# A change to a kernel

A Trainium2 kernel in raw Bass. Each change is traced through the code before it is run; then its result is given, and at the end why.

## The inputs

From the reference program:

~~~python
D_MODEL = 1024
BATCH = 1
SEQ = 1024
DEPTH = 1
CHUNK = 64
PLE_DIM = 256
NORM_EPS = 1e-6
NEG_INF = -1e30
GLA_HEADS = 4
GLA_DK = 128
GLA_DV = 256
GLA_GATE_RANK = 16
GLA_GATE_TEMP = 16.0
SWA_Q_HEADS = 16
SWA_KV_HEADS = 4
SWA_GROUP = SWA_Q_HEADS // SWA_KV_HEADS
SWA_HEAD_DIM = 64
SWA_WINDOW = 128
SWA_WINDOW_CHUNKS = SWA_WINDOW // CHUNK
PEER_HEADS = 8
PEER_NKEYS = 128
PEER_EXPERTS = PEER_NKEYS * PEER_NKEYS
PEER_QDIM = 256
PEER_HALF = PEER_QDIM // 2
PEER_TOPK = 16
PEER_TOKEN_BLOCK = 128
IN_SIZES = (GLA_HEADS * GLA_DK, GLA_HEADS * GLA_DK, GLA_HEADS * GLA_DV, GLA_HEADS * GLA_DV, GLA_GATE_RANK,
            SWA_Q_HEADS * SWA_HEAD_DIM, SWA_KV_HEADS * SWA_HEAD_DIM, SWA_KV_HEADS * SWA_HEAD_DIM)
IN_OFFSETS = tuple(sum(IN_SIZES[:i + 1]) for i in range(len(IN_SIZES) - 1))
IN_WIDTH = sum(IN_SIZES)
kernel_name = 'hybrid_gla_swa_peer_block'
_drawn_inputs = setup_inputs
def setup_inputs(seed: int = 0) -> dict:
    key = jax.random.key(seed)
    ks = jax.random.split(key, 24)
    f32 = jnp.float32
    L = DEPTH
    D = D_MODEL
    def nrm(k, shape, scale):
        return jax.random.normal(k, shape, f32) * scale
    def gain(k, shape):
        return 1.0 + 0.02 * jax.random.normal(k, shape, f32)
    return {
        'x': nrm(ks[0], (BATCH, SEQ, D), 1.0),
        'p': nrm(ks[1], (DEPTH, BATCH, SEQ, PLE_DIM), 1.0),
        'norm_mix': gain(ks[2], (L, D)),
        'w_in': nrm(ks[3], (L, D, IN_WIDTH), D ** -0.5),
        'w_gla_a2': nrm(ks[4], (L, GLA_GATE_RANK, GLA_HEADS * GLA_DK), GLA_GATE_RANK ** -0.5),
        'b_gla_a': 1.0 + nrm(ks[5], (L, GLA_HEADS * GLA_DK), 0.1),
        'gla_onorm': gain(ks[6], (L, GLA_DV)),
        'swa_sinks': nrm(ks[7], (L, SWA_Q_HEADS), 0.5),
        'w_gla_out': nrm(ks[8], (L, GLA_HEADS * GLA_DV, D), (GLA_HEADS * GLA_DV) ** -0.5),
        'w_swa_out': nrm(ks[9], (L, SWA_Q_HEADS * SWA_HEAD_DIM, D), (SWA_Q_HEADS * SWA_HEAD_DIM) ** -0.5),
        'w_branch_gate': nrm(ks[10], (L, D, 2 * D), D ** -0.5),
        'b_branch_gate': nrm(ks[11], (L, 2 * D), 0.02),
        'w_out': nrm(ks[12], (L, D, D), D ** -0.5),
        'norm_ffn': gain(ks[13], (L, D)),
        'peer_wq': nrm(ks[14], (L, D, PEER_HEADS * PEER_QDIM), D ** -0.5),
        'peer_subkeys': nrm(ks[15], (L, 2, PEER_NKEYS, PEER_HALF), PEER_HALF ** -0.5),
        'peer_u': nrm(ks[16], (L, PEER_EXPERTS, D), D ** -0.5),
        'peer_v': nrm(ks[17], (L, PEER_EXPERTS, D), 0.2),
        'norm_ple': gain(ks[18], (L, D)),
        'w_ple_gate': nrm(ks[19], (L, D, D), D ** -0.5),
        'w_ple_proj': nrm(ks[20], (L, PLE_DIM, D), PLE_DIM ** -0.5),
        'norm_final': gain(ks[21], (D,)),
    }
def setup_inputs(seed=0):
    import zlib
    import numpy as np
    out = dict(_drawn_inputs(seed))
    spreads = {}
    factors = {'norm_mix': 3.431,
     'b_gla_a': 2.963,
     'gla_onorm': 16.121,
     'swa_sinks': 64.0,
     'b_branch_gate': 8.0,
     'norm_ffn': 34.016,
     'norm_ple': 64.0,
     'norm_final': 7.544}
    for name, (base, spread) in spreads.items():
        noise = np.random.default_rng([zlib.crc32(name.encode()), seed]).standard_normal(out[name].shape)
        drawn = base * np.exp(spread * noise) if base else spread * noise
        out[name] = __import__('jax').numpy.asarray(drawn.astype(out[name].dtype))
    for name, factor in factors.items():
        out[name] = (out[name] * factor).astype(out[name].dtype)
    return out
~~~

## The kernel

This version passes the check below. Parts that the changes do not touch are left out, as marked.

~~~python
from contextlib import ExitStack
import numpy as np
import concourse.bass as bass
from concourse import mybir
ALU = mybir.AluOpType
ACT = mybir.ActivationFunctionType
AX = mybir.AxisListType
F32 = mybir.dt.float32
U32 = mybir.dt.uint32
P = 128
D = 1024
KT = D // P
SEQ = 1024
NTILE = SEQ // P
CHUNK = 64
EPS = 1e-6
GH, GDK, GDV, GRANK, GTEMP = 4, 128, 256, 16, 16.0
QH, KVH, HD = 16, 4, 64
GROUP = QH // KVH
BAND = 3 * CHUNK
FAR = 1e33
NH, NK, TOPK = 8, 128, 16
NHEAD = NTILE * NH
LOW = -3.0e38
SEGS = (1, 2, 2, 2, 1)
NSEG = len(SEGS)
TT = max(SEGS)
SEG = TT * P
AT = [sum(SEGS[:s]) for s in range(NSEG)]
PW = 256
RS = 3
US, VS, DS = 6, 8, 3
TK = 11
STEPS = TOPK // 2
VLAG = STEPS + 1
UEND = NHEAD * STEPS
VEND = UEND + VLAG
AHEAD = 2 * STEPS
HOSTED = {2: 0, 3: 1, 4: 2}
TAIL = ["T0", "T1", "pg0", "pg1", "pg2", "pg3", "pp", "T2"]
def front_names(s):
    two = SEGS[s] == 2
    names = ["nx", "hT0", "hT1", "ga", "gk0", "gk1", "la", "gv0", "gv1", "gv2", "gv3", "gq0", "gq1", "u0",
             "gr0", "gr1", "gr2", "gr3", "o0", "sk", "sv", "t0"]
    names += ["sq0", "o1", "sq1", "sq2", "t1", "sq3"] if two else ["sq0", "sq1", "sq2", "sq3"]
    names += TAIL if s in HOSTED else []
    if two:
        names += ["lg0", "bgg0", "ex0", "bgg1", "lg1", "glo0", "va0", "ex1", "bgg2", "lg2", "glo1", "va1", "ex2",
                  "bgg3", "lg3", "glo2", "va2", "ex3", "glo3", "va3"]
    else:
        names += ["lg0", "bgg0", "ex0", "bgg1", "lg1", "glo0", "va0", "ex1", "bgg2", "glo1", "va1", "bgg3", "glo2",
                  "glo3"]
    names += ["bgs0", "bgs1", "bgs2", "bgs3", "swo0", "swo1", "swo2", "swo3", "wo0", "wo1", "wo2", "wo3",
              "rt", "hb0", "hb1"]
    return names + [f"wq{j}" for j in range(NH + 1)]
PIECES = ([f"{w}{c}" for w, n in (("gk", 2), ("gv", 4), ("gq", 2), ("gr", 4)) for c in range(n)] + ["sk", "sv"]
          + [f"{w}{c}" for w, n in (("sq", 4), ("bgg", 4), ("glo", 4), ("bgs", 4), ("swo", 4), ("wo", 4), ("wq", NH),
                                    ("pg", 4)) for c in range(n)] + ["pp"])
BEHIND = {"hT0": "nx", "la": "ga", "u0": "la", "o0": "u0", "t0": "o0", "o1": "t0", "t1": "o1", "T1": "T0", "T2": "pp",
          "wo0": "swo3", "rt": "wo3", "hb0": "rt"}
BEHIND.update({f"ex{b}": f"lg{b}" for b in range(4)})
BEHIND.update({f"va{b}": f"ex{b}" for b in range(4)})
def plan():
    found = []
    for s in range(NSEG):
        names = [(HOSTED[s] if n in TAIL else s, n) for n in front_names(s)]
        last = [n for _, n in names].index("wq1")
        due = UEND // NTILE * AT[s] - AHEAD - 2
        begin = found[-1][0] + 1 if found else due - last
        at = {}
        for i, (of, n) in enumerate(names):
            step = begin + i * (due - begin) // last if i <= last else due + i - last
            step = max([step, *list(at.values())[-1:], at.get(BEHIND.get(n), step - 1) + 1])
            at[n] = step
            found.append((step, of, n))
    for s in (NSEG - 2, NSEG - 1):
        begin = UEND // NTILE * (AT[s] + SEGS[s]) + VLAG
        found += [(begin + i, s, n) for i, n in enumerate(TAIL)]
    return found
PLAN = plan()
FIRST, LAST = PLAN[0][0], PLAN[-1][0] + 1
STEP_OF = {(s, n): at for at, s, n in PLAN}
AT_STEP = {}
for _at, _s, _n in PLAN:
    AT_STEP.setdefault(_at, []).append((_s, _n))
def bank_uses(s, n):
    tt = SEGS[s]
    if n in ("hT0", "hT1", "hb0", "hb1", "t0", "t1"):
        return 2
    if n in ("ga", "la"):
        return 1 + tt
    if n == "T1":
        return 4
    if n == "pp":
        return 2 * tt
    if n[:2] == "va":
        return 6
    if n[:2] == "wq":
        return 2 - (n == "wq0") - (n == f"wq{NH}")
    return 1 if n in PIECES else 0
USES_END, _n = {}, 0
for _, _s, _name in PLAN:
    _n += bank_uses(_s, _name)
    USES_END[_s, _name] = _n
def has_vector_part(s, n):
    if n[:2] == "wq":
        return n != "wq0"
    return n in ("nx", "ga", "la", "u0", "o0", "o1", "T0", "pp", "T2", "wo3", "rt") or (
        n == "t0" and SEGS[s] == 2) or n[:2] in ("lg", "ex") or n[:3] in ("glo", "swo")
VEC_ORDER, _n = {}, 0
for _, _s, _name in PLAN:
    if has_vector_part(_s, _name):
        _n += 1
        VEC_ORDER[_s, _name] = _n
LOADS = [((s, n), n, USES_END[s, n] - (1 if n[:2] == "wq" and n != "wq0" else 0)) for _, s, n in PLAN if n in PIECES]
BATCHES = [sum(2 * t for t in SEGS[:s]) for s in range(NSEG + 1)]
def seg_of(i):
    return max(s for s in range(NSEG) if AT[s] <= i)
class Count:
    def __init__(self):
        self.n = 0
    def next(self):
        self.n += 1
        return self.n
def build(nc, a, out):
    with ExitStack() as ctx:
        def sb(name, shape, dt=F32):
            return ctx.enter_context(nc.sbuf_tensor(name, shape, dt))
        def ps(name, shape):
            return ctx.enter_context(nc.psum_tensor(name, shape, F32))
        def sem(name):
            return ctx.enter_context(nc.semaphore(name))
        def dram(name, shape):
            return nc.dram_tensor(name, shape, F32, kind="Internal").ap()
        x1_d = dram("x1_d", (NTILE, P, D))
        ident = sb("ident", [P, P])
        tri = sb("tri", [P, P])
        chunk_of = sb("chunk_of", [P, 2])
        dist = sb("dist", [P, 2, BAND])
        iota16 = sb("iota16", [P, TOPK])
        g_mix = sb("g_mix", [P, KT])
        g_ple = sb("g_ple", [P, KT])
        g_on = sb("g_on", [P, 2])
        b_bg = sb("b_bg", [P, 2 * KT])
        sinks = sb("sinks", [P, QH])
        g_ffn = sb("g_ffn", [P, D])
        wga = sb("wga", [P, KT, GRANK])
        wa2 = sb("wa2", [GRANK + 1, GH * GDK])
        subk = sb("subk", [P, 2, NK])
        eps = sb("eps", [P, 1])
        slab = sb("slab", [P, RS, KT * PW])
        hT = sb("hT", [P, KT, SEG])
        rX = sb("rX", [P, 2048])
        rA = sb("rA", [P, 2048])
        rB = sb("rB", [P, 2048])
        rC = sb("rC", [P, 2048])
        rD = sb("rD", [P, 2048])
        rE = sb("rE", [P, 2048])
        xs = rX[:].rearrange("p (t n) -> p t n", t=TT)
        sl = rX[:, 0:2 * GROUP * BAND].rearrange("p (j n) -> p j n", n=BAND)
        gv = rA[:].rearrange("p (t n) -> p t n", t=TT)
        sqT = rA[:].rearrange("p (f n) -> p f n", f=8)
        yswp = rA[:].rearrange("p (f n) -> p f n", f=8)
        gr = rB[:].rearrange("p (t n) -> p t n", t=TT)
        yswT = rB[:].rearrange("p (f n) -> p f n", f=8)
        ysc = rB[:, 0:1024].rearrange("p (b t n) -> p b t n", b=2, t=TT)
        yglT = rC[:].rearrange("p (f n) -> p f n", f=8)
        h2 = rC[:].rearrange("p (t n) -> p t n", t=TT)
        gqT = rD[:, 0:1024].rearrange("p (h n) -> p h n", h=GH)
        kdec = rD[:, 1024:2048].rearrange("p (t n) -> p t n", t=TT)
        mT = rD[:].rearrange("p (f n) -> p f n", f=8)
        pq = rD[:, 0:1024].rearrange("p (b f n) -> p b f n", b=2, f=2)
        loga = rE[:, 0:1024].rearrange("p (t n) -> p t n", t=TT)
        zs = rE[:, 1024:2048].rearrange("p (t n) -> p t n", t=TT)
        gates = rE[:].rearrange("p (f n) -> p f n", f=8)
        tgate = rX[:].rearrange("p (t n) -> p t n", t=TT)
        thT = rE[:].rearrange("p (f n) -> p f n", f=8)
        g_fin = rE[:, 1024:2048]
        tpT = rD[:, 0:512].rearrange("p (k n) -> p k n", k=2)
        skT = sb("skT", [P, 2, CHUNK + SEG])
        sv = sb("sv", [P, TT + 1, KVH * HD])
        aT = sb("aT", [GRANK + 1, SEG])
        dec = sb("dec", [P, GH, 2 * TT])
        state = sb("state", [P, 2, GH, GDV])
        stat_x = sb("stat_x", [P, 3, TT])
        stat_h = sb("stat_h", [P, 2, 3, TT])
        stat_t = sb("stat_t", [P, 3, 2 * TT])
        gstat = sb("gstat", [P, 3, GH])
        otok = sb("otok", [P, GH * GDV])
        yglp = otok[:].rearrange("p (b f n) -> p b f n", b=2, f=2)
        probs = sb("probs", [P, 2 * GROUP, 256])
        junk = probs[:, :, CHUNK:CHUNK + P]
        pT = sb("pT", [P, GROUP, 2, P])
        ths = [pT[:].rearrange("p j b n -> p (j b) n"), probs[:, :, CHUNK:CHUNK + P]]
        sm = sb("sm", [P, 5, 2 * GROUP])
        tX = sb("tX", [P, TT, D])
        ubuf = sb("ubuf", [P, US, D])
        vbuf = sb("vbuf", [P, VS, D])
        hbuf = sb("hbuf", [P, 2, D])
        acc = sb("acc", [P, D])
        diag = sb("diag", [P, DS, P])
        vals = sb("vals", [P, 2, NH, 2, TOPK])
        lidx = sb("lidx", [P, 2, NH, 2, TOPK], U32)
        lidf = sb("lidf", [P, 2, TOPK])
        tv = sb("tv", [P, TOPK])
        negmax = sb("negmax", [P, 1])
        pos = sb("pos", [P, TOPK], U32)
        posi = sb("posi", [P, 2, TOPK], U32)
        posf = sb("posf", [P, 2, TOPK])
        hot = sb("hot", [P, 2, TOPK, TOPK])
        cand = hot[:, 0].rearrange("p i j -> p (i j)")
        picked = sb("picked", [P, 2, TOPK])
        idx = sb("idx", [P, 4, TOPK], U32)
        gexp = sb("gexp", [P, 4, TOPK])
        gsum = sb("gsum", [P, 4, 1])
        ginv = sb("ginv", [P, 2, 1])
        dots = sb("dots", [P, 3, TOPK])
        bank = ps("bank", [P, 2, 512])
        wide = ps("wide", [P, 4, 512])
        ysum = ps("ysum", [P, 2, 512])
        const_in = sem("const_in")
        setup = sem("setup")
        x_in = sem("x_in")
        xres_in = sem("xres_in")
        slab_in = [sem(f"slab_in{i}") for i in range(RS)]
        bank_full = sem("bank_full")
        emptied = sem("emptied")
        vec_step = sem("vec_step")
        vec_done = sem("vec_done")
        squared = sem("squared")
        root_done = sem("root_done")
        scaled = sem("scaled")
        tail_scaled = sem("tail_scaled")
        gate_step = sem("gate_step")
        u_full = sem("u_full")
        o_full = sem("o_full")
        logit_full = sem("logit_full")
        window_exp = sem("window_exp")
        x1_out = sem("x1_out")
        h_in = sem("h_in")
        h_ready = sem("h_ready")
        tX_in = sem("tX_in")
        topk_step = sem("topk_step")
        topk_exp = sem("topk_exp")
        idx_ready = sem("idx_ready")
        u_in = [sem(f"u_in{i}") for i in range(US)]
        v_in = [sem(f"v_in{i}") for i in range(VS)]
        u_used = sem("u_used")
        v_used_dve = sem("v_used_dve")
        v_used_pe = sem("v_used_pe")
        gelu_done = sem("gelu_done")
        wts_step = sem("wts_step")
        diag_done = sem("diag_done")
        x2_step = sem("x2_step")
        x2_done = sem("x2_done")
        tp_in = sem("tp_in")
        gfin_in = sem("gfin_in")
        tail_out = [sem(f"tail_out{i}") for i in range(2)]
        consts = [(ident[:], a["ident"]), (tri[:], a["tri"]), (chunk_of[:], a["chunk_of"]),
                  (dist[:], a["dist"]), (iota16[:], a["iota16"].partition_broadcast(P)),
                  (g_mix[:], a["g_mix"]), (g_ple[:], a["g_ple"]), (g_on[:], a["g_on"]),
                  (b_bg[:], a["b_bg"]), (sinks[:], a["sinks"].partition_broadcast(P)),
                  (g_ffn[:], a["g_ffn"].partition_broadcast(P)), (wga[:], a["wga"]),
                  (wa2[:], a["wa2"]), (subk[:], a["subk"])]
        CONST_READY = 16 * len(consts)
        SETUP = 6
        x_t = a["x"].rearrange("(t p) d -> p t d", p=P)
        out_t = out.rearrange("(t p) d -> t p d", p=P)
        uw = [wide[:, 2 * b:2 * b + 2, :].rearrange("p b (h n) -> p (b h) n", h=2) for b in range(2)]
        ow = uw[0]
        def vector_done(eng, now, s, n):
            assert STEP_OF[s, n] < STEP_OF[now], (now, s, n)
            eng.wait_ge(vec_done, VEC_ORDER[s, n])
        def last_batch(s):
            return 2 * SEGS[s] - 1
        block = ctx.enter_context(nc.Block())
        @block.sync
        def _(sp):
            def tiles(t, s):
                return t[AT[s]:AT[s] + SEGS[s]].rearrange("t p d -> p t d")
            def x_rows(s):
                return x_t[:, AT[s]:AT[s] + SEGS[s], :]
            loaded = Count()
            def weights_for(n):
                while loaded.n < len(LOADS) and STEP_OF[LOADS[loaded.n][0]] <= n:
                    m = loaded.next() - 1
                    _, name, _ = LOADS[m]
                    if m >= RS:
                        sp.wait_ge(bank_full, LOADS[m - RS][2])
                    sp.dma_start(slab[:, m % RS, :], a["slabs"][PIECES.index(name)]).then_inc(slab_in[m % RS], 16)
            def after_stage(at, s, n):
                if at == 1 and n == f"ex{last_batch(s)}":
                    sp.wait_ge(window_exp, WEXP * BATCHES[s + 1])
                    sp.dma_start(xs[:, 0:SEGS[s], :], x_rows(s)).then_inc(xres_in, 16)
                if at == 2 and n == "wo3":
                    sp.wait_ge(vec_done, VEC_ORDER[s, "wo3"])
                    sp.dma_start(tiles(x1_d, s), xs[:, 0:SEGS[s], :]).then_inc(x1_out, 16)
                if at == 2 and n == "rt" and s + 1 < NSEG:
                    sp.wait_ge(x1_out, 16 * (s + 1))
                    sp.wait_ge(vec_done, VEC_ORDER[s, "rt"])
                    sp.dma_start(xs[:, 0:SEGS[s + 1], :], x_rows(s + 1)).then_inc(x_in, 16)
                if at == 0 and n == "T0":
                    host = [h for h in HOSTED if HOSTED[h] == s]
                    if host:
                        sp.wait_ge(bank_full, USES_END[host[0], "sq3"])
                    elif s == NSEG - 2:
                        sp.wait_ge(bank_full, USES_END[NSEG - 1, f"wq{NH}"])
                    else:
                        sp.wait_ge(bank_full, USES_END[s - 1, "pp"])
                    sp.dma_start(tpT[:, :, 0:SEGS[s] * P], a["pT"][:, :, AT[s] * P:(AT[s] + SEGS[s]) * P]
                                 ).then_inc(tp_in, 16)
                if at == 1 and n == "pg3":
                    sp.wait_ge(bank_full, USES_END[s, "pg3"])
                    sp.dma_start(g_fin, a["g_fin"].partition_broadcast(P)).then_inc(gfin_in, 16)
                if at == 2 and n == "T2":
                    sp.wait_ge(vec_done, VEC_ORDER[s, "T2"])
                    t0 = AT[s]
                    for t in range(SEGS[s]):
                        sp.dma_start(out_t[t0 + t], tX[:, (t0 + t) % 2, :]).then_inc(tail_out[(t0 + t) % 2], 16)
            sp.dma_start(xs[:, 0:SEGS[0], :], x_rows(0)).then_inc(x_in, 16)
            for dst, src in consts:
                sp.dma_start(dst, src).then_inc(const_in, 16)
            for n in range(FIRST, LAST + 2):
                i, at = divmod(n + AHEAD, UEND // NTILE)
                if at == 0 and 0 <= i < NTILE:
                    sp.wait_ge(x1_out, 16 * (seg_of(i) + 1))
                    if i >= 2:
                        sp.wait_ge(u_used, (i - 1) * NH * TOPK)
                    sp.dma_start(hbuf[:, i % 2, :], x1_d[i]).then_inc(h_in, 16)
                i, at = divmod(n - 62, UEND // NTILE)
                if at == 0 and 0 <= i < NTILE:
                    if i >= 2:
                        sp.wait_ge(tail_out[i % 2], 16 * (i // 2))
                    sp.dma_start(tX[:, i % 2, :], x1_d[i]).then_inc(tX_in, 16)
                for at in range(4):
                    for s, name in AT_STEP.get(n - at, []):
                        after_stage(at, s, name)
                weights_for(n + 2)
            assert loaded.n == len(LOADS)
            for slot in range(2):
                sp.wait_ge(tail_out[slot], 16 * NTILE // 2)
        @block.gpsimd
        def _(pool):
            def gather(rows, dst, b, k, done):
                nc.gpsimd.indirect_dma_start(
                    out=dst, out_offset=None, in_=rows,
                    in_offset=bass.IndirectOffsetOnAxis(ap=idx[:, b, k:k + 1], axis=0)).then_inc(done, 16)
            for n in range(0, VEND):
                for at in (2 * n, 2 * n + 1):
                    if n < UEND:
                        g, k = divmod(at, TOPK)
                        if k == 0:
                            pool.wait_ge(idx_ready, g + 1)
                        if at >= US:
                            pool.wait_ge(u_used, at - US + 1)
                        gather(a["u"], ubuf[:, at % US, :], g % 4, k, u_in[at % US])
                for at in (2 * (n - VLAG), 2 * (n - VLAG) + 1):
                    if n >= VLAG:
                        g, k = divmod(at, TOPK)
                        if at >= VS:
                            pool.wait_ge(v_used_pe if k % 2 else v_used_dve, (at - VS) // 2 + 1)
                        gather(a["v"], vbuf[:, at % VS, :], g % 4, k, v_in[at % VS])
        @block.tensor
        def _(pe):
            mm = nc.tensor.matmul
            used = Count()
            pieces = Count()
            def bank_for():
                n = used.next() - 1
                if n >= 2:
                    pe.wait_ge(emptied, n - 1)
                return bank[:, n % 2, :]
            def emptied_through(s, n):
                pe.wait_ge(emptied, USES_END[s, n])
            def next_piece():
                n = pieces.next() - 1
                pe.wait_ge(slab_in[n % RS], 16 * (n // RS + 1))
                return slab[:, n % RS, :].rearrange("p (k n) -> p k n", k=KT)
            def turned(src, f0, tt):
                for f in range(f0, f0 + 4, 2):
                    b = bank_for()
                    for g in range(2):
                        for t in range(tt):
                            c0 = (g * tt + t) * P
                            m = nc.tensor.transpose(b[:, c0:c0 + P], src[:, t, (f + g) * P:(f + g) * P + P], ident[:])
                    m.then_inc(bank_full, 1)
            def by_feature(src, tt):
                w = next_piece()
                b = bank_for()
                for g in range(2):
                    for k in range(KT):
                        m = mm(b[:, g * tt * P:(g + 1) * tt * P], w[:, k, g * P:g * P + P], src[:, k, 0:tt * P],
                               start=(k == 0), stop=(k == KT - 1))
                m.then_inc(bank_full, 1)
            def by_token(src, tt):
                w = next_piece()
                b = bank_for()
                for t in range(tt):
                    for k in range(KT):
                        m = mm(b[:, t * PW:t * PW + PW], src[:, k, t * P:t * P + P], w[:, k, :],
                               start=(k == 0), stop=(k == KT - 1))
                m.then_inc(bank_full, 1)
            def u_of(t):
                for half in range(2):
                    r0 = half * CHUNK
                    for h in range(GH):
                        m = mm(uw[half][:, h, :], kdec[r0:r0 + CHUNK, t, h * GDK:h * GDK + GDK],
                               gv[r0:r0 + CHUNK, t, h * GDV:h * GDV + GDV], start=True, stop=True)
                    m.then_inc(u_full, 1)
            def o_of(t):
                for half in range(2):
                    r0 = half * CHUNK
                    c0 = t * P + r0
                    for h in range(GH):
                        m = mm(ow[r0:r0 + CHUNK, h, :], gqT[:, h, c0:c0 + CHUNK], state[:, half, h, :],
                               start=True, stop=True)
                m.then_inc(o_full, 1)
            def turn_o():
                for odd in range(2):
                    b = bank_for()
                    for j in range(4):
                        f = 2 * j + odd
                        m = nc.tensor.transpose(b[:, j * P:j * P + P], otok[:, f * P:f * P + P], ident[:])
                    m.then_inc(bank_full, 1)
            def logits(batch):
                t = batch // 2
                for e in range(2):
                    g = 2 * (batch % 2) + e
                    r0 = (g % 2) * HD
                    for j in range(GROUP):
                        o = wide[:, 2 * e + j // 2, (j % 2) * BAND:(j % 2) * BAND + BAND]
                        m = mm(o, sqT[r0:r0 + HD, (g // 2) * GROUP + j, t * P:t * P + P],
                               skT[r0:r0 + HD, g // 2, t * P:t * P + BAND], start=True, stop=True)
                m.then_inc(logit_full, 1)
            def values(batch):
                t = batch // 2
                for e in range(2):
                    g = 2 * (batch % 2) + e
                    r0 = (g % 2) * HD
                    for half in range(2):
                        b = bank_for()
                        for j in range(2):
                            for blk in range(2):
                                c0 = (2 * j + blk) * P
                                m = nc.tensor.transpose(b[:, c0:c0 + P], probs[:, GROUP * e + 2 * half + j,
                                                                              blk * P:blk * P + P], ident[:])
                        m.then_inc(bank_full, 1)
                    pe.wait_ge(emptied, used.n)
                    b = bank_for()
                    for blk in range(2):
                        m = mm(b[r0:r0 + HD, :], sv[:, t + blk, g * HD:g * HD + HD], pT[:, :, blk, :],
                               start=(blk == 0), stop=(blk == 1))
                    m.then_inc(bank_full, 1)
            def stage(s, n):
                tt, now = SEGS[s], (s, n)
                kind, c = (n[:-1], int(n[-1])) if n[-1].isdigit() else (n, 0)
                if kind == "hT":
# ... lines 458 to 559 left out
            def add_row(m):
                at = 2 * m + 1
                i, within = divmod(m, UEND // NTILE)
                if within == 0 and i:
                    pe.wait_ge(x2_done, i)
                pe.wait_ge(diag_done, m + 1)
                pe.wait_ge(v_in[at % VS], (at // VS + 1) * 16)
                for c in range(2):
                    ins = mm(ysum[:, c, :], diag[:, m % DS, :], vbuf[:, at % VS, c * 512:c * 512 + 512],
                             start=(within == 0), stop=(within == UEND // NTILE - 1))
                ins.then_inc(v_used_pe, 1)
# ... lines 571 to 579 left out
        def _(act):
# ... lines 581 to 584 left out
            def full():
                n = used.next()
                act.wait_ge(bank_full, n)
                return bank[:, (n - 1) % 2, :]
            def copied(dst, src, **kw):
                fn(dst, src, kw.pop("func", ACT.Copy), **kw).then_inc(emptied, 1)
            def square_sums(pieces):
                for src, dst in pieces:
                    if squares.n:
                        act.wait_ge(squared, squares.n)
                    squares.next()
                    fn(junk[:, 0:src.shape[-1] // P, :], src.rearrange("p (j n) -> p j n", n=P), ACT.Square,
                       accum_out=dst).then_inc(squared, 1)
                act.wait_ge(squared, squares.n)
            def root(dst, src, width):
                fn(dst, src, ACT.Sqrt, bias=eps[:], scale=1.0 / width).then_inc(root_done, 1)
            def pair(dst, f, tt, **kw):
                copied(dst[:, f:f + 2, 0:tt * P], full()[:, 0:2 * tt * P].rearrange("p (f n) -> p f n", f=2), **kw)
            def rows(dst, c, tt, **kw):
                copied(dst[:, 0:tt, c * PW:c * PW + PW], full()[:, 0:tt * PW].rearrange("p (t n) -> p t n", t=tt), **kw)
            def scaled_pair(dst, f, tt, gain, **kw):
                b = full()
                for g in range(2):
                    m = fn(dst[:, f + g, 0:tt * P], b[:, g * tt * P:(g + 1) * tt * P], ACT.Copy,
                           scale=gain[:, f + g:f + g + 1])
                m.then_inc(emptied, 1)
            def sigmoids(f, b0, tt):
                b = full()
                for g in range(2):
                    m = fn(gates[:, f + g, 0:tt * P], b[:, g * tt * P:(g + 1) * tt * P], ACT.Sigmoid,
                           bias=b_bg[:, b0 + f + g:b0 + f + g + 1])
                m.then_inc(emptied, 1)
            def window_exps():
                for j in range(2 * GROUP):
                    fn(probs[:, j, CHUNK:256], sl[:, j, :], ACT.Exp, bias=sm[:, 1, j:j + 1],
                       accum_out=sm[:, 3, j:j + 1]).then_inc(window_exp, 1)
                fn(sm[:, 4, :], sm[:, 2, :], ACT.Exp).then_inc(window_exp, 1)
            def window_out(batch):
                t = batch // 2
                for e in range(2):
                    g = 2 * (batch % 2) + e
                    r0 = (g % 2) * HD
                    for half in range(2):
                        copied(pT[:, 2 * half:2 * half + 2, :, :].rearrange("p j b n -> p (j b) n"),
                               full().rearrange("p (j n) -> p j n", n=P))
                    copied(yswT[r0:r0 + HD, (g // 2) * GROUP:(g // 2) * GROUP + GROUP, t * P:t * P + P],
                           full()[r0:r0 + HD, :].rearrange("p (j n) -> p j n", j=GROUP))
            def turn_o(t):
                for odd in range(2):
                    copied(yglT[:, odd:8:2, t * P:t * P + P], full().rearrange("p (f n) -> p f n", f=4),
                           scale=g_on[:, odd:odd + 1])
            def stage(s, n):
                tt, now = SEGS[s], (s, n)
                kind, c = (n[:-1], int(n[-1])) if n[-1].isdigit() else (n, 0)
                if n == "nx":
# ... lines 640 to 690 left out
                elif kind == "bgg":
                    if c == 0 and s in HOSTED:
                        vector_done(act, now, HOSTED[s], "T2")
                    sigmoids(2 * c, 0, tt)
                elif kind == "ex":
# ... lines 696 to 723 left out
                elif n == "T0":
                    act.wait_ge(x2_done, AT[s] + tt)
                    square_sums([(tX[:, (AT[s] + t) % 2, :], stat_t[:, 0, t:t + 1]) for t in range(tt)])
                    root(stat_t[:, 1, 0:tt], stat_t[:, 0, 0:tt], D)
                elif n == "T1":
                    vector_done(act, now, s, "T0")
                    for t in range(tt):
                        fn(ths[t], tX[:, (AT[s] + t) % 2, :].rearrange("p (f n) -> p f n", n=P), ACT.Copy,
                           scale=stat_t[:, 2, t:t + 1]).then_inc(tail_scaled, 1)
                    for f in range(0, KT, 2):
# ... lines 734 to 745 left out
            def peer_exp(m):
                act.wait_ge(topk_step, TK * m + 6)
                if m >= 4:
                    act.wait_ge(wts_step, 2 * (m - 3))
                fn(gexp[:, m % 4, :], tv[:], ACT.Exp, bias=negmax[:], accum_out=gsum[:, m % 4, :]).then_inc(topk_exp, 1)
            def gelu(g):
                act.wait_ge(u_used, (g + 1) * TOPK)
                fn(dots[:, g % 3, :], dots[:, g % 3, :], ACT.Gelu_apprx_tanh).then_inc(gelu_done, 1)
            def diagonal(m):
                g, k = divmod(2 * m + 1, TOPK)
                act.wait_ge(wts_step, 2 * (g + 1))
                if m >= DS:
                    act.wait_ge(v_used_pe, m - DS + 1)
                fn(diag[:, m % DS, :], ident[:], ACT.Copy, scale=dots[:, g % 3, k:k + 1]).then_inc(diag_done, 1)
# ... lines 760 to 773 left out
        def _(dve):
# ... lines 775 to 778 left out
            def step(ins):
                steps.next()
                ins.then_inc(vec_step, 1)
            def settle():
                if steps.n:
                    dve.wait_ge(vec_step, steps.n)
            def inverse(dst, src):
                dve.wait_ge(root_done, roots.next())
                step(v.reciprocal(dst, src))
            def states(s, t):
                for half in range(2):
                    settle()
                    dve.wait_ge(u_full, 2 * (AT[s] + t) + half + 1)
                    for h in range(GH):
                        step(v.scalar_tensor_tensor(
                            out=state[:, half, h, :], in0=state[:, 1 - half, h, :],
                            scalar=dec[:, h, 2 * t + half:2 * t + half + 1], in1=uw[half][:, h, :],
                            op0=ALU.mult, op1=ALU.add))
            def gated_o(t):
                inverse(gstat[:, 2, :], gstat[:, 1, :])
                settle()
                for h in range(GH):
                    step(v.scalar_tensor_tensor(
                        out=otok[:, h * GDV:h * GDV + GDV], in0=ow[:, h, :], scalar=gstat[:, 2, h:h + 1],
                        in1=gr[:, t, h * GDV:h * GDV + GDV], op0=ALU.mult, op1=ALU.mult))
# ... lines 804 to 819 left out
            def normed_probs(s, batch):
                dve.wait_ge(window_exp, WEXP * (BATCHES[s] + batch + 1))
                step(v.tensor_tensor(sm[:, 3, :], sm[:, 3, :], sm[:, 4, :], ALU.add))
                settle()
                step(v.reciprocal(sm[:, 4, :], sm[:, 3, :]))
                settle()
                step(v.tensor_tensor(probs[:, :, CHUNK:256], probs[:, :, CHUNK:256],
                                     sm[:, 4, :].unsqueeze(2).broadcast_to([P, 2 * GROUP, BAND]), ALU.mult))
            def largest(s, h):
                lists = []
                for t in range(SEGS[s]):
                    for half in range(2):
                        slot = (AT[s] + t) % 2
# ... lines 833 to 845 left out
            def stage(s, n):
                tt = SEGS[s]
                kind, c = (n[:-1], int(n[-1])) if n[-1].isdigit() else (n, 0)
                if bank_uses(s, n):
# ... lines 850 to 896 left out
                elif n == "T0":
                    inverse(stat_t[:, 2, 0:tt], stat_t[:, 1, 0:tt])
                elif n == "pp":
                    xt = [tX[:, (AT[s] + t) % 2, :].rearrange("p (f n) -> p f n", n=P) for t in range(tt)]
                    for t in range(tt):
                        step(v.tensor_tensor(ths[t], ths[t], tgate[:, t, :].rearrange("p (f n) -> p f n", n=P), ALU.mult))
                    settle()
                    for t in range(tt):
                        step(v.tensor_tensor(xt[t], xt[t], ths[t], ALU.add))
                    settle()
                    for t in range(tt):
                        step(v.scalar_tensor_tensor(out=ths[t], in0=xt[t], scalar=1.0, in1=xt[t], op0=ALU.mult,
                                                    op1=ALU.mult, accum_out=stat_t[:, 0, TT + t:TT + t + 1]))
                elif n == "T2":
                    inverse(stat_t[:, 2, TT:TT + tt], stat_t[:, 1, TT:TT + tt])
                    settle()
                    dve.wait_ge(gfin_in, 16 * (s + 1))
                    for t in range(tt):
                        row = tX[:, (AT[s] + t) % 2, :]
                        step(v.scalar_tensor_tensor(out=row, in0=row, scalar=stat_t[:, 2, TT + t:TT + t + 1],
                                                    in1=g_fin, op0=ALU.mult, op1=ALU.mult))
                settle()
                dve.sem_inc(vec_done, 1)
            def topk(m, j):
                base = TK * m
                slot, h = m // NH % 2, m % NH
                val = vals[:, slot, h]
                if base + j:
                    dve.wait_ge(topk_step, base + j)
                if j == 0:
                    ins = v.tensor_tensor(cand.rearrange("p (i j) -> p i j", i=TOPK),
                                          val[:, 0, :].unsqueeze(2).broadcast_to([P, TOPK, TOPK]),
                                          val[:, 1, :].unsqueeze(1).broadcast_to([P, TOPK, TOPK]), ALU.add)
                elif j == 1:
                    if m:
                        dve.wait_ge(topk_exp, m)
                    ins = v.max(tv[:, 0:8], cand)
                elif j == 2:
                    ins = v.max_index(pos[:, 0:8], tv[:, 0:8], cand)
                elif j == 3:
                    ins = v.match_replace(cand, tv[:, 0:8], cand, LOW)
                elif j == 4:
                    ins = v.max(tv[:, 8:16], cand)
                elif j == 5:
                    v.max_index(pos[:, 8:16], tv[:, 8:16], cand)
                    ins = v.tensor_scalar(negmax[:], tv[:, 0:1], -1.0, None, ALU.mult)
                elif j == 6:
                    v.tensor_scalar(posi[:, 0], pos[:], 4, None, ALU.logical_shift_right)
                    v.tensor_scalar(posi[:, 1], pos[:], 15, None, ALU.bitwise_and)
                    ins = v.tensor_copy(lidf[:], lidx[:, slot, h])
                elif j == 7:
                    ins = v.tensor_copy(posf[:], posi[:])
                elif j == 8:
                    ins = v.tensor_tensor(hot[:], iota16[:].unsqueeze(1).unsqueeze(1).broadcast_to([P, 2, TOPK, TOPK]),
                                          posf[:].unsqueeze(3).broadcast_to([P, 2, TOPK, TOPK]), ALU.is_equal)
                elif j == 9:
                    ins = v.tensor_tensor(hot[:], hot[:], lidf[:].unsqueeze(2).broadcast_to([P, 2, TOPK, TOPK]), ALU.mult)
                else:
                    ins = v.tensor_reduce(picked[:].rearrange("p q k -> p (q k)"),
                                          hot[:].rearrange("p q k i -> p (q k) i"), AX.X, ALU.add)
                ins.then_inc(topk_step, 1)
            def numbers(m):
                dve.wait_ge(topk_step, TK * (m + 1))
                if m >= 4:
                    dve.wait_ge(v_used_pe, (m - 3) * STEPS)
                    dve.wait_ge(v_used_dve, (m - 3) * STEPS)
                v.scalar_tensor_tensor(out=idx[:, m % 4, :], in0=picked[:, 0, :], scalar=float(NK),
                                       in1=picked[:, 1, :], op0=ALU.mult, op1=ALU.add).then_inc(idx_ready, 1)
            def topk_at(n, at):
                m, within = divmod(2 * n + at, TOPK)
                if 0 <= m + 2 < NHEAD:
                    if within < TK:
                        topk(m + 2, within)
                    elif within == TK:
                        numbers(m + 2)
            def norm_rows(i):
                s = seg_of(i)
                dve.wait_ge(h_in, 16 * (i + 1))
                v.scalar_tensor_tensor(out=hbuf[:, i % 2, :], in0=hbuf[:, i % 2, :],
                                       scalar=stat_h[:, s % 2, 2, i - AT[s]:i - AT[s] + 1],
                                       in1=g_ffn[:], op0=ALU.mult, op1=ALU.mult).then_inc(h_ready, 1)
            def dot(at):
                g, k = divmod(at, TOPK)
                i = g // NH
                if at % (NH * TOPK) == 0:
                    dve.wait_ge(h_ready, i + 1)
                if g >= 3 and k == 0:
                    dve.wait_ge(diag_done, (g - 2) * STEPS)
                dve.wait_ge(u_in[at % US], (at // US + 1) * 16)
                row = ubuf[:, at % US, :]
                v.scalar_tensor_tensor(out=row, in0=row, scalar=1.0, in1=hbuf[:, i % 2, :], op0=ALU.mult, op1=ALU.mult,
                                       accum_out=dots[:, g % 3, k:k + 1]).then_inc(u_used, 1)
            def weights(g):
                dve.wait_ge(topk_exp, g + 1)
                v.reciprocal(ginv[:, g % 2, :], gsum[:, g % 4, :]).then_inc(wts_step, 1)
                dve.wait_ge(gelu_done, g + 1)
                dve.wait_ge(wts_step, 2 * g + 1)
                v.scalar_tensor_tensor(out=dots[:, g % 3, :], in0=dots[:, g % 3, :], scalar=ginv[:, g % 2, :],
                                       in1=gexp[:, g % 4, :], op0=ALU.mult, op1=ALU.mult).then_inc(wts_step, 1)
            def add_row(m):
                at = 2 * m
                g, k = divmod(at, TOPK)
                i, within = divmod(m, UEND // NTILE)
                if k == 0:
                    dve.wait_ge(wts_step, 2 * (g + 1))
                if m:
                    dve.wait_ge(v_used_dve, m)
                if within == 0 and i:
                    dve.wait_ge(x2_done, i)
                dve.wait_ge(v_in[at % VS], (at // VS + 1) * 16)
                weight = dots[:, g % 3, k:k + 1]
                if within == 0:
                    ins = v.tensor_scalar(acc[:], vbuf[:, at % VS, :], weight, None, ALU.mult)
                else:
                    ins = v.scalar_tensor_tensor(out=acc[:], in0=vbuf[:, at % VS, :], scalar=weight, in1=acc[:],
                                                 op0=ALU.mult, op1=ALU.add)
                ins.then_inc(v_used_dve, 1)
            def second_residual(i):
                last = (i + 1) * (UEND // NTILE)
                dve.wait_ge(v_used_dve, last)
                dve.wait_ge(tX_in, 16 * (i + 1))
                row = tX[:, i % 2, :]
                v.tensor_tensor(row, row, acc[:], ALU.add).then_inc(x2_step, 1)
                dve.wait_ge(v_used_pe, last)
                dve.wait_ge(x2_step, i + 1)
                halves = row.rearrange("p (c n) -> p c n", c=2)
                v.tensor_tensor(halves, halves, ysum[:], ALU.add).then_inc(x2_done, 1)
            v.memset(eps[:], EPS).then_inc(setup, 1)
            v.memset(aT[:], 1.0).then_inc(setup, 1)
            v.memset(skT[:, :, 0:CHUNK], 0.0).then_inc(setup, 1)
            v.memset(sv[:, 0, :], 0.0).then_inc(setup, 1)
            v.memset(probs[:], 0.0).then_inc(setup, 1)
            v.memset(state[:, 1], 0.0).then_inc(setup, 1)
            dve.wait_ge(setup, SETUP)
            dve.wait_ge(const_in, CONST_READY)
            for n in range(FIRST, LAST + 1):
                for at in range(2):
                    if 0 <= n < UEND:
                        dot(2 * n + at)
                    topk_at(n, at)
                if VLAG <= n < VEND:
                    add_row(n - VLAG)
                for s, name in AT_STEP.get(n - 1, []):
                    if has_vector_part(s, name):
                        stage(s, name)
                if n % STEPS == 0 and 1 <= n // STEPS <= NHEAD:
                    weights(n // STEPS - 1)
                i, within = divmod(n + 8, UEND // NTILE)
                if within == 0 and 0 <= i < NTILE:
                    norm_rows(i)
                i, within = divmod(n - VLAG + 1, UEND // NTILE)
                if within == 0 and 1 <= i <= NTILE:
                    second_residual(i - 1)
WEXP = 2 * GROUP + 1
def shape_tables():
    q = np.arange(P)[:, None]
    k = np.arange(P)[None, :]
    tri = ((q // CHUNK == k // CHUNK) & (q > k)).astype(np.float32)
    chunk_of = (q // CHUNK == np.arange(2)[None, :]).astype(np.float32)
    col = np.arange(BAND)[None, :]
    near = (col // CHUNK == q // CHUNK) | (col // CHUNK == q // CHUNK + 1)
    far = np.abs(q - (col - CHUNK)).astype(np.float32)
    later = np.where(near, far, FAR).astype(np.float32)
    first = np.where(near & (col >= CHUNK), far, FAR).astype(np.float32)
    return {"ident": np.eye(P, dtype=np.float32), "tri": tri, "chunk_of": chunk_of,
            "dist": np.stack([first, later], 1), "iota16": np.arange(TOPK, dtype=np.float32)}
def kernel(**inputs):
    import concourse.bacc as bacc
    from concourse.bass_utils import run_bass_kernel_spmd
    a = {k: np.asarray(v) for k, v in inputs.items()}
    def feature_major(g, n):
        return np.ascontiguousarray(g.reshape(n, P).T)
    def by_rows(w):
        return w.reshape(-1, P, w.shape[1]).transpose(1, 0, 2).reshape(P, -1)
    w = a["w_in"][0]
    at = np.cumsum([0, 512, 512, 1024, 1024, GRANK, 1024, 256, 256])
    gq, gk, gvw, grw, ga, sq, sk, svw = (w[:, at[i]:at[i + 1]] for i in range(8))
    order = [4 * (2 * (f // GROUP) + half) + f % GROUP for f in range(8) for half in range(2)]
    sq = sq.reshape(D, QH, HD)[:, order].reshape(D, D)
    swo = a["w_swa_out"][0].reshape(QH, HD, D)[order].reshape(D, D)
    bg, glo, wo, wq, pg = a["w_branch_gate"][0], a["w_gla_out"][0], a["w_out"][0], a["peer_wq"][0], a["w_ple_gate"][0]
    parts = {"gk": gk, "gv": gvw, "gq": gq, "gr": grw, "sk": sk, "sv": svw, "sq": sq, "bgg": bg[:, :D], "glo": glo,
             "bgs": bg[:, D:], "swo": swo, "wo": wo, "wq": wq, "pg": pg}
    slabs = np.zeros((len(PIECES), P, KT * PW), np.float32)
    for n, name in enumerate(PIECES):
        if name == "pp":
            slabs[n] = by_rows(a["w_ple_proj"][0])
        else:
            kind, c = (name[:-1], int(name[-1])) if name[-1].isdigit() else (name, 0)
            slabs[n] = by_rows(parts[kind][:, c * PW:c * PW + PW])
    arrays = {
        "x": a["x"].reshape(SEQ, D), "slabs": slabs,
        "pT": a["p"].reshape(SEQ, 2, P).transpose(2, 1, 0),
        "g_mix": feature_major(a["norm_mix"][0], KT), "g_ple": feature_major(a["norm_ple"][0], KT),
        "g_on": feature_major(a["gla_onorm"][0], 2), "b_bg": feature_major(a["b_branch_gate"][0], 2 * KT),
        "sinks": a["swa_sinks"][0], "g_ffn": a["norm_ffn"][0], "g_fin": a["norm_final"],
        "wga": by_rows(ga).reshape(P, KT, GRANK),
        "wa2": np.concatenate([a["w_gla_a2"][0], a["b_gla_a"]], 0),
        "subk": a["peer_subkeys"][0].transpose(2, 0, 1),
        "u": a["peer_u"][0], "v": a["peer_v"][0], **shape_tables(),
    }
    arrays = {k: np.ascontiguousarray(v) for k, v in arrays.items()}
    nc = bacc.Bacc("TRN2", target_bir_lowering=False, num_devices=1)
    aps = {k: nc.dram_tensor(f"in_{k}", v.shape, F32, kind="ExternalInput").ap() for k, v in arrays.items()}
    out = nc.dram_tensor("out_0", (SEQ, D), F32, kind="ExternalOutput").ap()
    build(nc, aps, out)
    r = run_bass_kernel_spmd(nc, [{f"in_{k}": v for k, v in arrays.items()}], core_ids=[0])
    return r.results[0]["out_0"].reshape(1, SEQ, D)
~~~

## The check

Each version is built for the chip and then run in the instruction-level simulator with its race detector on. The run must end, and the outputs must be finite and agree with the reference within bounds. A version can fail by a data race, a semaphore race, a deadlock, NaN or inf, wrong values, a read of memory that it has not written, or a refusal by the build. The simulator fills memory that was never written with NaN and refuses most reads of bytes that still belong to an earlier tile. The race detector takes semaphore waits and drains, with what follows from them, as order. Queue order serves between TensorE's matmuls and transposes, except in the row-tile case below; on another engine it does not order a compute instruction's write after an earlier compute instruction's read, whatever the distance. It also counts as data races, when nothing orders them, two engines on one PSUM bank and 32-partition quadrant, reads included; two matmuls from different row tiles of one tiling mode into one bank and quadrant; and two Pool instructions in which different Q7 cores both read or both write the same 16 partitions, the cores being counted from each operand's start partition. A wait on an engine's compute instruction covers its earlier compute instructions. Most reads of SBUF or PSUM bytes last written under another tensor's name are refused, padding included.

## Change 1, to the kernel above

~~~diff
--- before.py
+++ after.py
@@ -22,7 +22,7 @@
 NH, NK, TOPK = 8, 128, 16
 NHEAD = NTILE * NH
 LOW = -3.0e38
-SEGS = (1, 2, 2, 2, 1)
+SEGS = (2, 2, 2, 2)
 NSEG = len(SEGS)
 TT = max(SEGS)
 SEG = TT * P
@@ -36,7 +36,7 @@
 UEND = NHEAD * STEPS
 VEND = UEND + VLAG
 AHEAD = 2 * STEPS
-HOSTED = {2: 0, 3: 1, 4: 2}
+HOSTED = {2: 0, 3: 1}
 TAIL = ["T0", "T1", "pg0", "pg1", "pg2", "pg3", "pp", "T2"]
 def front_names(s):
     two = SEGS[s] == 2
@@ -239,7 +239,7 @@
         x1_out = sem("x1_out")
         h_in = sem("h_in")
         h_ready = sem("h_ready")
-        tX_in = sem("tX_in")
+        tX_in = [sem(f"tX_in{i}") for i in range(2)]
         topk_step = sem("topk_step")
         topk_exp = sem("topk_exp")
         idx_ready = sem("idx_ready")
@@ -331,7 +331,7 @@
                 if at == 0 and 0 <= i < NTILE:
                     if i >= 2:
                         sp.wait_ge(tail_out[i % 2], 16 * (i // 2))
-                    sp.dma_start(tX[:, i % 2, :], x1_d[i]).then_inc(tX_in, 16)
+                    sp.dma_start(tX[:, i % 2, :], x1_d[i]).then_inc(tX_in[i % 2], 16)
                 for at in range(4):
                     for s, name in AT_STEP.get(n - at, []):
                         after_stage(at, s, name)
@@ -1014,7 +1014,7 @@
             def second_residual(i):
                 last = (i + 1) * (UEND // NTILE)
                 dve.wait_ge(v_used_dve, last)
-                dve.wait_ge(tX_in, 16 * (i + 1))
+                dve.wait_ge(tX_in[i % 2], 16 * (i // 2 + 1))
                 row = tX[:, i % 2, :]
                 v.tensor_tensor(row, row, acc[:], ALU.add).then_inc(x2_step, 1)
                 dve.wait_ge(v_used_pe, last)
~~~

### Trace

1. Hunks.
 - `SEGS = (2, 2, 2, 2)`: NSEG 5 to 4, AT = 0, 2, 4, 6; TT and all shapes stay.
 - `HOSTED = {2: 0, 3: 1}`: tails 0 and 1 run inside segments 2 and 3; tails 2 and 3 run at the end.
 - `tX_in` becomes two semaphores, for `tX` slots 0 and 1.
 - The `tX` load increments `tX_in[i % 2]`.
 - `second_residual` waits `tX_in[i % 2]` for `16 * (i // 2 + 1)`.

2. The schedule. A two-tile segment without a tail has 63 names before `wq0`, so `last` = 64; with a tail it is 72. Segment 0 has due -18, begin -82, end -11. Segment 1 runs from -10 to due 110, end 117. Segment 2 runs from 118 to 238, end 245. Segment 3 runs from 246 to 366, end 373. Tails: `64*6+9` = 393 and `64*8+9` = 521, so LAST = 529. Segment 0 gets one name per step, the others 120 steps for 64 or 72 names. The assert in `vector_done` therefore has distinct steps wherever the names are in order.

3. Do the hosted tails come late enough, and free `tX` early enough? In segment 2, T0 is name 28: 118 + 46 = 164. `second_residual(1)` runs at n = 136, giving x2_done 2. T2 is name 35, step 176; its stores issue at n = 178. The load of tile 2 comes at n = 62 + 128 = 190 and waits `tail_out[0]` 16, already issued. Segment 3: T0 at 292 against x2_done 4 at 264; T2 at 304, load of tile 4 at 318. Tail 2: T0 at 393 against 392; T2 at 400, load of tile 6 at 446. Tail 3: 521 against 520. SP never waits on a store that it issues later.

4. Is `tX_in` counted correctly? Tiles 0, 2, 4, 6 give slot 0 16, 32, 48, 64; `second_residual(6)` waits 64. Load i+2 waits `tail_out[i % 2]`, whose store follows T2, x2_done and the earlier `tX_in` wait. One load at most is in flight per semaphore, the form the Trainium skill's DMA page asks for. No printed use of the unindexed name remains.

5. Does `h_in`, still one semaphore, become ambiguous? `seg_of(1)` was 1 and is now 0, so hbuf load 1 (n = 48) waits only x1_out 16, and `i >= 2` skips the u_used wait. Load 0 issues at n = -16. Could both be in flight? Before n = 48 SP has done `weights_for(49)`, which reaches bgg1 (step 48) and waits for bank_full through LOADS[m-3], sq2 of segment 1. On PE, sq2 follows t0, which transposes `otok`, written by the DVE's `gated_o` in o0. PE's wait for that is in left-out lines, but the data requires it. The DVE runs that part near n = 24, after `norm_rows(0)` at n = -8 waited h_in 16. Thus load 0 has landed. Load 2 waits u_used 128, after `norm_rows(1)` at n = 56.

6. Is x1 stored before it is reloaded? Segment 0's wo3 is at -23, its store at -21, hbuf load 0 at -16. Segment 1's wo3 is at 100, its store at 102, load of tile 2 at 112. `tX` loads come 78 steps after the hbuf load of the same tile, past its x1_out wait.

7. Top-k: `wq1`'s vector part is at 64·AT - 17, and topk of that tile starts at 64·AT - 16. The previous tile's head 7 ends at 64·AT - 19, so `vals` is not overwritten before its use in program order. The waits inside `largest` are left out.

8. End tails. For tail 2 SP waits `USES_END[3, "wq8"]`, step 373, before `tpT` in rD is loaded; tail 3 waits tail 2's pp. Both tiles use `ths[0]` and `ths[1]`, and `tpT` has room for 256 columns. `tail_out` ends at 4·16 per slot, equal to `16 * NTILE // 2`.

9. Is segment 0 legal with two tiles? `state[:, 1]`, `skT` and `sv` start zeroed, and the state parity returns after four chunks. Whether tile 1 picks `dist[:, 1]` or, by `s == 0`, `dist[:, 0]` lies in left-out `biased`; nothing printed shows a fault.

10. Weighing: the riskiest access is hbuf load 1 with its weakened wait, closed by `sp.wait_ge(bank_full, LOADS[m - RS][2])` through the DVE. The `tX` reuse closes with the per-slot semaphores. The remaining doubt is the mask choice for tile 1. The forecast is a pass.

Verdict before the run: it passes the check (chance of passing: 80 in 100).

### Result

The version passed the check. It also gave the right result on a Trainium2 chip.

## Why change 1 passed

A near version failed with a semaphore race:

~~~text
SemaphoreRace: DVE (I-26415) waits for semaphore $123 tX_in >= 112, which can be met by SP (I-541) (incremented it to 112) and also by SP (I-543) (incremented it to 128): on hardware the wait may pass after either.
~~~

From that version to this one:

~~~diff
--- before.py
+++ after.py
@@ -240,5 +240,5 @@
         h_in = sem("h_in")
         h_ready = sem("h_ready")
-        tX_in = sem("tX_in")
+        tX_in = [sem(f"tX_in{i}") for i in range(2)]
         topk_step = sem("topk_step")
         topk_exp = sem("topk_exp")
@@ -332,5 +332,5 @@
                     if i >= 2:
                         sp.wait_ge(tail_out[i % 2], 16 * (i // 2))
-                    sp.dma_start(tX[:, i % 2, :], x1_d[i]).then_inc(tX_in, 16)
+                    sp.dma_start(tX[:, i % 2, :], x1_d[i]).then_inc(tX_in[i % 2], 16)
                 for at in range(4):
                     for s, name in AT_STEP.get(n - at, []):
@@ -1015,5 +1015,5 @@
                 last = (i + 1) * (UEND // NTILE)
                 dve.wait_ge(v_used_dve, last)
-                dve.wait_ge(tX_in, 16 * (i + 1))
+                dve.wait_ge(tX_in[i % 2], 16 * (i // 2 + 1))
                 row = tX[:, i % 2, :]
                 v.tensor_tensor(row, row, acc[:], ALU.add).then_inc(x2_step, 1)
~~~

The place most easily broken is the load of x1 into `tX` for tiles 6 and 7. With two-tile segments, tiles 4 and 5 share one tail: its `T2` stands at step 400 and releases both `tail_out` slots. SP reaches the load of tile 6 at n = 446 and of tile 7 at n = 510, waiting for `tail_out[0]` and `tail_out[1]` at 48. No printed plan step or slab load holds SP between them, so SP can issue both before the DVE, at n = 456, has passed the wait for tile 6.

With one `tX_in` that wait is for 112. The message names SP increments to 112 and 128: at 16 per load, the seventh and eighth, which are the loads of tiles 6 and 7. `dve.wait_ge(tX_in[i % 2], 16 * (i // 2 + 1))` separates them: tile 6 needs 64 on slot 0, tile 7 64 on slot 1. Load i+2 on a slot waits for the store of tile i, which follows its `tX_in` wait through `x2_done`.

The first kernel kept one semaphore safely: tile 5's store followed `T2` of tiles 5 and 6, hence the wait for tile 6. The deciding rule is in the message, and the Trainium skill's DMA page gives a form that meets it: one semaphore per in-flight slot. The near version on a chip: not run.

The trace in hindsight. The forecast was right. Step 4 decided it: one load at most per `tX_in` semaphore, because load i+2 waits for a store that follows `x2_done`. Recounted values there hold: 16, 32, 48, 64 per slot. It did not say that loads 6 and 7 can be in flight together, which is the case that the split closes. Step 5 rested partly on left-out lines, PE's wait before transposing `otok`; step 7 left the waits in `largest` open, and step 9 the mask choice in `biased`. The pass settles these for the simulator, and the chip run gave the right result.

To carry over. When a schedule change lets one event release several buffer slots, check whether loads into two slots can be in flight on one counting semaphore before the first is waited for; a semaphore per slot, reloaded only after that slot's wait, closes it.
